# Final layer's last gate chunk and closing residual reworked to run one token half at a time

A Trainium2 kernel in raw Bass, reviewed for correctness before it was run.

## The reference

~~~python
import math
import jax, jax.numpy as jnp
from jax import lax
import numpy as np
D_MODEL = 2048
BATCH = 1
SEQ = 256
DEPTH = 2
N_MIXERS = 2
PLE_DIM = 256
CONV_K = 31
FFN_CONV_K = 3
D_FF = 5632
DIFF_HEAD_DIM = 128
DIFF_HEADS = D_MODEL // (2 * DIFF_HEAD_DIM)
Q_BLOCK = 128
N_CONV_LAYERS = (DEPTH + 1) // 2
N_ATTN_LAYERS = DEPTH // 2
RMS_EPS = 1e-6
LN_EPS = 1e-5
MASK_VALUE = -1e30
kernel_name = "hybrid_conformer_conv_diff_attn_convffn"
def rms_norm(x, g, eps=RMS_EPS):
    xf = x.astype(jnp.float32)
    y = xf * lax.rsqrt(jnp.mean(xf * xf, axis=-1, keepdims=True) + eps)
    return (y * g.astype(jnp.float32)).astype(x.dtype)
def layer_norm(x, g, b, eps=LN_EPS):
    xf = x.astype(jnp.float32)
    mu = jnp.mean(xf, axis=-1, keepdims=True)
    xc = xf - mu
    y = xc * lax.rsqrt(jnp.mean(xc * xc, axis=-1, keepdims=True) + eps)
    return (y * g.astype(jnp.float32) + b.astype(jnp.float32)).astype(x.dtype)
def causal_dwconv(x, w):
    k, c = w.shape
    return lax.conv_general_dilated(
        x, w[:, None, :].astype(x.dtype), window_strides=(1,), padding=[(k - 1, 0)],
        dimension_numbers=("NWC", "WIO", "NWC"), feature_group_count=c)
def lambda_init_fn(layer_idx):
    return 0.8 - 0.6 * math.exp(-0.3 * layer_idx)
def conformer_conv(x, w_pw1, b_pw1, w_dw, b_dw, ln_g, ln_b, w_pw2, b_pw2):
    a, g = jnp.split(x @ w_pw1 + b_pw1, 2, axis=-1)
    u = a * jax.nn.sigmoid(g)
    u = causal_dwconv(u, w_dw) + b_dw
    u = jax.nn.silu(layer_norm(u, ln_g, ln_b))
    return u @ w_pw2 + b_pw2
def diff_attention(x, w_qkv, lq1, lk1, lq2, lk2, subln_g, w_o, lambda_init):
    b, s, _ = x.shape
    q, k, v = jnp.split(x @ w_qkv, 3, axis=-1)
    q = q.reshape(b, s, DIFF_HEADS, 2, DIFF_HEAD_DIM)
    k = k.reshape(b, s, DIFF_HEADS, 2, DIFF_HEAD_DIM)
    v = v.reshape(b, s, DIFF_HEADS, 2 * DIFF_HEAD_DIM)
    f32 = jnp.float32
    lam = (jnp.exp(jnp.sum(lq1.astype(f32) * lk1.astype(f32)))
           - jnp.exp(jnp.sum(lq2.astype(f32) * lk2.astype(f32))) + lambda_init)
    nb = s // Q_BLOCK
    q_blocks = q.reshape(b, nb, Q_BLOCK, DIFF_HEADS, 2, DIFF_HEAD_DIM).transpose(1, 0, 2, 3, 4, 5)
    q_pos = jnp.arange(s).reshape(nb, Q_BLOCK)
    k_pos = jnp.arange(s)
    scale = DIFF_HEAD_DIM ** -0.5
    def attend_block(args):
        qb, qp = args
        sc = jnp.einsum("bqhcd,bkhcd->bhcqk", qb, k).astype(f32) * scale
        sc = jnp.where(qp[:, None] >= k_pos[None, :], sc, MASK_VALUE)
        pr = jax.nn.softmax(sc, axis=-1)
        wts = pr[:, :, 0] - lam * pr[:, :, 1]
        return jnp.einsum("bhqk,bkhe->bqhe", wts.astype(v.dtype), v)
    o = lax.map(attend_block, (q_blocks, q_pos))
    o = o.transpose(1, 0, 2, 3, 4).reshape(b, s, DIFF_HEADS, 2 * DIFF_HEAD_DIM)
    o = rms_norm(o, subln_g) * (1.0 - lambda_init)
    return o.reshape(b, s, D_MODEL) @ w_o
def conv_ffn(x, w_in, w_dw, w_out):
    u = causal_dwconv(x @ w_in, w_dw)
    g, up = jnp.split(u, 2, axis=-1)
    return (jax.nn.silu(g) * up) @ w_out
def per_layer_embed(h, p_i, pre_g, w_gate, b_gate, w_proj, post_g):
    gate = jax.nn.sigmoid(rms_norm(h, pre_g) @ w_gate + b_gate)
    return rms_norm(gate * (p_i @ w_proj), post_g)
def setup_inputs(seed: int = 0) -> dict:
    key = jax.random.key(seed)
    ks = jax.random.split(key, 32)
    D, F, dh = D_MODEL, D_FF, DIFF_HEAD_DIM
    na, nb = N_CONV_LAYERS, N_ATTN_LAYERS
    nrm = lambda k, shape, s: jax.random.normal(k, shape, jnp.float32) * s
    gain = lambda k, shape: 1.0 + 0.05 * jax.random.normal(k, shape, jnp.float32)
    return {
        "x": nrm(ks[0], (BATCH, SEQ, D), 1.0),
        "p": nrm(ks[1], (DEPTH, BATCH, SEQ, PLE_DIM), 1.0),
        "pre_mix_g": gain(ks[2], (DEPTH, D)),
        "post_mix_g": gain(ks[3], (DEPTH, D)),
        "conv_w_pw1": nrm(ks[4], (na, D, 2 * D), D ** -0.5),
        "conv_b_pw1": nrm(ks[5], (na, 2 * D), 0.02),
        "conv_w_dw": nrm(ks[6], (na, CONV_K, D), CONV_K ** -0.5),
        "conv_b_dw": nrm(ks[7], (na, D), 0.02),
        "conv_ln_g": gain(ks[8], (na, D)),
        "conv_ln_b": nrm(ks[9], (na, D), 0.02),
        "conv_w_pw2": nrm(ks[10], (na, D, D), D ** -0.5),
        "conv_b_pw2": nrm(ks[11], (na, D), 0.02),
        "attn_w_qkv": nrm(ks[12], (nb, D, 3 * D), D ** -0.5),
        "attn_lambda_q1": nrm(ks[13], (nb, dh), 0.1),
        "attn_lambda_k1": nrm(ks[14], (nb, dh), 0.1),
        "attn_lambda_q2": nrm(ks[15], (nb, dh), 0.1),
        "attn_lambda_k2": nrm(ks[16], (nb, dh), 0.1),
        "attn_subln_g": gain(ks[17], (nb, 2 * dh)),
        "attn_w_o": nrm(ks[18], (nb, D, D), D ** -0.5),
        "pre_ffn_g": gain(ks[19], (DEPTH, D)),
        "post_ffn_g": gain(ks[20], (DEPTH, D)),
        "ffn_w_in": nrm(ks[21], (DEPTH, D, 2 * F), D ** -0.5),
        "ffn_w_dw": nrm(ks[22], (DEPTH, FFN_CONV_K, 2 * F), FFN_CONV_K ** -0.5),
        "ffn_w_out": nrm(ks[23], (DEPTH, F, D), F ** -0.5),
        "ple_pre_g": gain(ks[24], (DEPTH, D)),
        "ple_w_gate": nrm(ks[25], (DEPTH, D, D), D ** -0.5),
        "ple_b_gate": nrm(ks[26], (DEPTH, D), 0.02),
        "ple_w_proj": nrm(ks[27], (DEPTH, PLE_DIM, D), PLE_DIM ** -0.5),
        "ple_post_g": gain(ks[28], (DEPTH, D)),
    }
def reference(x, p, pre_mix_g, post_mix_g, conv_w_pw1, conv_b_pw1, conv_w_dw, conv_b_dw,
              conv_ln_g, conv_ln_b, conv_w_pw2, conv_b_pw2, attn_w_qkv, attn_lambda_q1,
              attn_lambda_k1, attn_lambda_q2, attn_lambda_k2, attn_subln_g, attn_w_o,
              pre_ffn_g, post_ffn_g, ffn_w_in, ffn_w_dw, ffn_w_out, ple_pre_g, ple_w_gate,
              ple_b_gate, ple_w_proj, ple_post_g):
    h = x
    for i in range(DEPTH):
        hn = rms_norm(h, pre_mix_g[i])
        j = i // N_MIXERS
        if i % N_MIXERS == 0:
            y = conformer_conv(hn, conv_w_pw1[j], conv_b_pw1[j], conv_w_dw[j], conv_b_dw[j],
                               conv_ln_g[j], conv_ln_b[j], conv_w_pw2[j], conv_b_pw2[j])
        else:
            y = diff_attention(hn, attn_w_qkv[j], attn_lambda_q1[j], attn_lambda_k1[j],
                               attn_lambda_q2[j], attn_lambda_k2[j], attn_subln_g[j],
                               attn_w_o[j], lambda_init_fn(i))
        h = h + rms_norm(y, post_mix_g[i])
        f = conv_ffn(rms_norm(h, pre_ffn_g[i]), ffn_w_in[i], ffn_w_dw[i], ffn_w_out[i])
        h = h + rms_norm(f, post_ffn_g[i])
        h = h + per_layer_embed(h, p[i], ple_pre_g[i], ple_w_gate[i], ple_b_gate[i],
                                ple_w_proj[i], ple_post_g[i])
    return h
_drawn_inputs = setup_inputs
def setup_inputs(seed=0):
    import zlib
    import numpy as np
    out = dict(_drawn_inputs(seed))
    spreads = {}
    factors = {'attn_lambda_q1': 64.0,
     'attn_lambda_k1': 54.752,
     'attn_subln_g': 2.691,
     'ple_pre_g': 4.48,
     'ple_b_gate': 24.143,
     'attn_lambda_q2': 6.281,
     'attn_lambda_k2': 6.853}
    for name, (base, spread) in spreads.items():
        noise = np.random.default_rng([zlib.crc32(name.encode()), seed]).standard_normal(out[name].shape)
        drawn = base * np.exp(spread * noise) if base else spread * noise
        out[name] = __import__('jax').numpy.asarray(drawn.astype(out[name].dtype))
    for name, factor in factors.items():
        out[name] = (out[name] * factor).astype(out[name].dtype)
    return out
~~~

## The kernel before

This version passed the check below.

Parts that the change does not touch are left out, as marked.

~~~python
import math
from contextlib import ExitStack
import concourse.bass as bass
from concourse import mybir
F32 = mybir.dt.float32
F32R = mybir.dt.float32r
ALU = mybir.AluOpType
ACT = mybir.ActivationFunctionType
AX_X = mybir.AxisListType.X
P = 128
RING = 4
UNIT_KT = 2
UNIT_N = 512
PAIR_N = UNIT_N // 2
RMS_EPS = 1e-6
LN_EPS = 1e-5
MASK = -1e30
class Tally:
    def __init__(self, sem):
        self.sem, self.n, self.loop = sem, 0, None
    def mark(self, ins):
        ins.then_inc(self.sem, 1)
        self.n += 1
    def value(self):
        return self.n if self.loop is None else self.loop[0] * self.loop[1] + self.n
    def enter(self, i, per):
# ... lines 27 to 33 left out
def trunk(nc, t, out):
    D = t["x"].shape[2]
    T = t["x"].shape[1]
    FF = t["ffn_w_out"].shape[1]
    DEPTH = t["p"].shape[0]
    PLE = t["p"].shape[3]
    CK = t["conv_w_dw"].shape[1]
    FK = t["ffn_w_dw"].shape[1]
    DH = t["attn_lambda_q1"].shape[1]
    HEADS = D // (2 * DH)
    KT = D // P
    FT = FF // P
    HALVES = T // P
    NC = D // UNIT_N
    UPC = KT // UNIT_KT
    FUPC = FT // UNIT_KT
    PIECES = NC * HALVES
    assert (DH, HALVES, FK, PLE, UPC, FUPC, DEPTH) == (P, 2, 3, 2 * P, 8, 22, 2)
    LAMBDA_INIT = 0.8 - 0.6 * math.exp(-0.3 * 1)
    SCALE = DH ** -0.5
    CH_GLU, CH_FFN, CH_QK = D // PAIR_N, FF // PAIR_N, D // PAIR_N
    ACT_PAIRS = 5
    PE_TAPS = 14
    WARM_UP, WARM, MIX_WARM, END_WARM = 6, 5, (17, 13), 10
    GRING = 12
    PAIRS = 2 * CH_GLU
    SUMMED = PAIRS - 2
    SLOT_OF = (6, 10, 7, 11, 0, 4, 8, 1, 2, 3, 5, 9)
    EARLY = (2, 2)
    place, UNITS = {}, 0
    for name, units in (("pw2", NC * UPC),
                        ("up0", CH_FFN * UPC), ("down0", NC * FUPC), ("proj0", NC - EARLY[0]), ("gate0", UPC), ("gates0", (NC - 1) * UPC),
                        ("early1", EARLY[1]), ("qk", CH_QK * UPC), ("v", NC * UPC), ("wo", NC * UPC),
                        ("up1", CH_FFN * UPC), ("down1", NC * FUPC), ("proj1", NC - EARLY[1]), ("gate1", UPC), ("gates1", (NC - 1) * UPC)):
        place[name] = UNITS
        UNITS += units
    made_before, chunks = {}, 0
    for name in place:
        stage = name.rstrip("01")
        if name == "pw2" or stage in ("down", "gate", "early", "proj", "gates", "v", "wo"):
            made_before[name] = chunks
            chunks += {"gate": 1, "gates": NC - 1, "early1": EARLY[1], "proj": NC - EARLY[1]}.get(name if name == "early1" else stage, NC)
    sets_before = {"up0": 0, "qk": CH_FFN, "up1": CH_FFN + CH_QK}
    ADD = {"mix0": 0, "ffn0": 1, "ple0": 2, "mix1": 3, "ffn1": 4, "ple1": 5}
    LEFT = {"ln": 0, "ffn0": 1, "ple0": 2, "mix1": 3, "attn": 4, "ffn1": 5, "ple1": 6}
    HNORM = {"mix0": 0, "ffn0": 1, "ple0": 2, "mix1": 3, "ffn1": 4, "ple1": 5}
    ON_PE = (3, 5, 7)
    ON_DVE = tuple(n for n in range(PIECES) if n not in ON_PE)
    BLOCKS, PV_LAG = HEADS * HALVES, 6
    STEPS = BLOCKS + 2
    V_START = 2
    BPC = BLOCKS // NC
    V_POS = [V_START + a * (NC * UPC - 2 - V_START) // (STEPS - 1) for a in range(STEPS)]
    V_NEW = [b - a for a, b in zip([0] + V_POS, V_POS)]
    V_COPY = {next(a for a in range(STEPS) if V_POS[a] >= UPC * (c + 1)): c for c in range(NC - 1)}
    arena = -(-nc.sbuf_base // 32) * 32
    SLOT = 4096
    top = [arena + 4 * FT * 2 * T]
    nbytes = lambda shape: 4 * math.prod(shape[1:])
    def sb(name, shape, dt=F32):
        at = top[0]
        top[0] += -(-nbytes(shape) // 32) * 32
        return nc.alloc_sbuf_tensor_at(name, shape, dt, offset=at)
# ... lines 97 to 157 left out
    PAD = CK - 1
# ... lines 159 to 191 left out
    z_saved = [nc.dram_tensor(f"z_saved{layer}", [P, HALVES, EARLY[layer] * UNIT_N], F32, kind="Internal").ap()
               for layer in range(DEPTH)]
    ctx = ExitStack()
    with ctx:
        def sem(name):
            return ctx.enter_context(nc.semaphore(name))
        ps = ctx.enter_context(nc.psum_tensor("ps", [P, 8, UNIT_N], F32))
# ... lines 199 to 337 left out
        def _(sp):
# ... lines 339 to 424 left out
            for k, n in enumerate(ON_DVE):
                c, half, columns = piece(n)
                sp.wait_ge(h_updated, PIECES * ADD["ple1"] + k + 1)
                sp.dma_start(rows[:, half, columns], h[:, half, columns]).then_inc(out_stored, 16)
            sp.wait_ge(out_stored, 16 * PIECES)
        @block.gpsimd
        def _(pool):
            nc.gpsimd.memset(ident[:], 0.0).then_inc(pool_consts, 1)
            pool.wait_ge(pool_consts, 1)
            nc.gpsimd.affine_select(out=ident[:], in_=ident[:], compare_op=ALU.not_equal, fill=1.0, base=0,
# ... lines 435 to 444 left out
            powers = [0]
            def power(dst, src, n):
                powers[0] += 1
                pool.wait_ge(var_ready, powers[0])
                nc.gpsimd.tensor_tensor(dst, src, minus_half[:, 0:n], ALU.pow).then_inc(rstd_ready, 1)
            def load_gain(src):
                pool.dma_start(gain[:], src.partition_broadcast(P)).then_inc(gain_landed, 16)
            def load_bias(src):
                pool.dma_start(bias[:], src.partition_broadcast(P)).then_inc(bias_landed, 16)
            pool.wait_ge(pool_consts, 6)
            power(rstd[:], meansq[:], HALVES)
            pool.wait_ge(glu_used, UPC)
            load_gain(t["post_mix_g"][0])
            pool.wait_ge(cols_turned, len(groups))
            load_bias(t["conv_b_pw2"][0])
            power(rstd[:], meansq[:], HALVES)
# ... lines 461 to 463 left out
            for layer in range(DEPTH):
                if layer == 1:
# ... lines 466 to 468 left out
                    for k, n in enumerate(("q1", "k1", "q2", "k2")):
                        pool.dma_start(lam_rows[:, k], t[f"attn_lambda_{n}"][0].partition_broadcast(P)).then_inc(lam_landed, 16)
                    pool.wait_ge(h_updated, PIECES * (ADD["ple0"] + 1))
                    load_gain(t["post_mix_g"][1])
                    nc.gpsimd.memset(mask[:], 0.0).then_inc(pool_consts, 1)
# ... lines 474 to 479 left out
                    power(rstd[:], meansq[:], HALVES)
                power(rstd[:], meansq[:], HALVES)
                if layer == 0:
                    pool.wait_ge(p_turned, 2)
                    pool.dma_start(p_rows[:], rows_of_p(1)).then_inc(p_landed, 16)
                pool.wait_ge(mid_ready, CH_FFN * (layer + 1) + 1)
                load_gain(t["post_ffn_g"][layer])
                power(rstd[:], meansq[:], HALVES)
                pool.wait_ge(early_stored, 16 * (layer + 1))
                pool.wait_ge(units_used, used(place[f"down{layer}"] + NC * FUPC))
                pool.dma_start(z[:, :, 0:EARLY[layer] * UNIT_N], z_saved[layer][:]).then_inc(early_landed, 16)
                pool.wait_ge(h_updated, PIECES * (ADD[f"ffn{layer}"] + 1))
                load_gain(t["ple_post_g"][layer])
                load_bias(t["ple_b_gate"][layer])
                power(rstd[:], meansq[:], HALVES)
                power(rstd[:], meansq[:], HALVES)
        @block.scalar
        def _(act):
            act.sem_inc(stats_done, 1)
            act.sem_inc(hstats_done, 1)
            def split(i, per, first, n):
                for u in range(first, first + n):
                    act.wait_ge(landed[u % RING], plus(i, 32 * per // RING, 32 * (u // RING + 1)))
                    act.wait_ge(units_used, plus(i, per, slot_free(u)))
                    nc.scalar.copy(w_hi[:, u % RING], raw[:, u % RING]).then_inc(hi_split, 1)
            def chunk(i, per, first, post, tail=0, done=0):
                n = UPC - max(tail, 1)
                split(i, per, first + RING + done, n - done)
                post()
                split(i, per, first + RING + n, UPC - tail - n)
            def col(name, k=0):
                return cols[:, bass.ds(k + col_at[name], 1)]
            def h_squares(norm, add=None, pieces=range(PIECES)):
                for n in pieces:
                    c, half, columns = piece(n)
                    if add is None:
                        act.wait_ge(x_landed[c], 32)
                    else:
                        act.wait_ge(h_updated, PIECES * ADD[add] + n + 1)
                    act.wait_ge(hstats_done, PIECES * HNORM[norm] + n + 1)
                    nc.scalar.activation(h_sink[:], h[:, half, columns], ACT.Square,
                                         accum_out=hstat[:, half, c:c + 1]).then_inc(hstats_done, 1)
            def x_high(left, scale, kts=range(KT)):
                for kt in kts:
                    if kt % 4 == 0:
                        act.wait_ge(turned, PIECES * (LEFT[left] - 1) + kt // 2 + 2)
                    nc.scalar.activation(x[:, kt, 0], tiles[:, turned_at(left, kt)], ACT.Copy, scale=scale(kt)).then_inc(x_hi, 1)
            def y_squares(k, source, c, made):
                for half in range(HALVES):
                    made(half)
                    act.wait_ge(stats_done, k + (half + 1))
                    nc.scalar.activation(y_sink[:], source(half), ACT.Square,
                                         accum_out=stat[:, half, bass.ds(c, 1)]).then_inc(stats_done, 1)
            def new_h(add, left, scale, first):
                x_high(left, scale, range(KT // 2))
                h_squares(left, add, range(PIECES // 2))
                x_high(left, scale, range(KT // 2, KT))
                split(None, 0, first + RING, 2)
                h_squares(left, add, range(PIECES // 2, PIECES))
                split(None, 0, first + RING + 2, 2)
            def new_h_behind(add, left, scale, first, project):
                project(0)
                split(None, 0, first + 2, 1)
                project(1)
# ... lines 544 to 553 left out
                split(None, 0, first + 7, 1)
            def keep_rstd(n, bank=6):
                act.wait_ge(spread, n)
                nc.scalar.copy(rstd_all[:], ps[:, bank, 0:T]).then_inc(rstd_all_ready, 1)
            def keep_columns(some):
                for g in some:
                    _, rows, of, first = groups[g]
                    act.wait_ge(cols_turned, g + 1 if g < 2 else len(groups))
                    dst = {"cols": cols, "conv": wconv}[of]
                    bank, at = column_bank(g)
                    nc.scalar.copy(dst[:, first:first + rows], ps[:, bank, at:at + rows]).then_inc(cols_ready, 1)
            keep_columns(range(1))
            h_squares("mix0", pieces=range(PIECES - HALVES))
# ... lines 567 to 571 left out
            nc.scalar.copy(p_32[:], ps[:, 4].rearrange("p (k t) -> p k t", t=T)).then_inc(p_copied, 1)
            act.wait_ge(cols_ready, len(groups))
            def gate_of(p):
                c, q = divmod(p, 2)
# ... lines 576 to 579 left out
                else:
                    act.wait_ge(glu_scaled, p + 1)
                    source = glu[:, 2 + q]
                nc.scalar.activation(glu_gate[:, q], source, ACT.Sigmoid, bias=col("conv_b_pw1", KT + p)).then_inc(gates_ready, 1)
            def square(p):
                if p < 2:
# ... lines 586 to 662 left out
            for layer in range(DEPTH):
# ... lines 664 to 745 left out
                def up_chunk(i, c, s):
# ... lines 747 to 749 left out
                    split(i, per, first + 2 * RING, RING)
                    act.wait_ge(units_used, plus(i, per, used(first + UPC)))
                    act.wait_ge(mid_ready, c + (layer * CH_FFN + 1))
                    nc.scalar.copy(ext[:, :, FK - 1:], ps[:, 4 * s:4 * s + 4, T:2 * T]).then_inc(low_copied, 1)
# ... lines 754 to 765 left out
                    ahead(3)
                with act.Fori(0, CH_FFN // 2) as i:
                    for s in range(2):
                        up_chunk(i, i * 2 + s, s)
                def down_chunk(i, c, cc, last):
                    per, first = 2 * FUPC, place[f"down{layer}"] + FUPC * (c if i is None else cc)
                    split(i, per, first + 2 * RING, FUPC - RING - 1)
                    y_squares(c * HALVES + PIECES * ADD[f"ffn{layer}"], lambda half: ps[:, c * HALVES + half], c,
                              lambda half: wait_chunk(act, f"down{layer}", c, half, plus(i, per, used(first + FUPC))))
                    split(i, per, first + FUPC + RING - 1, 1 if last else 1 + RING)
                with act.Fori(0, NC // 2 - 1) as i:
                    for cc in range(2):
                        down_chunk(i, i * 2 + cc, cc, False)
                down_chunk(None, NC - 2, 0, False)
                down_chunk(None, NC - 1, 1, True)
                def sigmoid(c):
                    for half in range(HALVES):
                        act.wait_ge(biased, c * HALVES + (HALVES * NC * (layer + 1) + half + 1))
                        nc.scalar.activation(sig[:, half], sig[:, half], ACT.Sigmoid).then_inc(sig_done, 1)
                def squares(c):
                    y_squares(c * HALVES + PIECES * ADD[f"ple{layer}"],
                              lambda half: z[:, half, bass.ds(c * UNIT_N, UNIT_N)], c,
                              lambda half: act.wait_ge(z_done, c * HALVES + (PIECES * layer + half + 1)))
                def project(c):
                    act.wait_ge(units_used, used(place[f"proj{layer}"] + c - EARLY[layer] + 1))
                    b = 2 * (c % 2)
                    nc.scalar.copy(z[:, :, UNIT_N * c:UNIT_N * (c + 1)], ps[:, b:b + 2]).then_inc(proj_ready, 1)
                gain_of = lambda kt: col("ple_pre_g", layer * KT + kt)
                first = place[f"gate{layer}"]
                new_h_behind(f"ffn{layer}", f"ple{layer}", gain_of, first, lambda c: project(EARLY[layer] + c))
                if layer == 0:
                    p_high(2)
                def gate(i, c, tail=0):
                    def post():
                        sigmoid(c)
                        squares(c)
                    chunk(i, UPC, place[f"gates{layer}"] + (0 if i is not None else UPC * (c - 1)), post, tail)
                def first_post():
                    sigmoid(0)
                    squares(0)
                chunk(None, 0, first, first_post, done=RING)
                last = layer + 1 == DEPTH
                with act.Fori(0, NC - 1 - last) as i:
                    gate(i, i + 1)
                if last:
                    gate(None, NC - 1, tail=RING)
                    for k, n in enumerate(ON_PE):
                        _, half, columns = piece(n)
                        act.wait_ge(sums_made, k + 1)
                        nc.scalar.copy(h[:, half, columns], ps[:, k]).then_inc(sums_kept, 1)
                        act.wait_ge(sums_kept, k + 1)
                        act.dma_start(out[0].rearrange("(h p) n -> p h n", p=P)[:, half, columns],
                                      h[:, half, columns]).then_inc(out_stored, 16)
        @block.vector
        def _(dve):
            dve.sem_inc(split_done, RING)
            dve.sem_inc(set_free, 2)
            dve.sem_inc(mid_ready, 1)
            step = Tally(dve_step)
            stats = [0]
            def split(i, per, first, n):
                for u in range(first, first + n):
                    dve.wait_ge(hi_split, plus(i, per, u + 1))
                    dve.wait_ge(units_used, plus(i, per, slot_free(u)))
                    nc.vector.tensor_tensor(w_lo[:, u % RING], raw[:, u % RING], w_hi[:, u % RING].bitcast(F32),
                                            ALU.subtract).then_inc(split_done, 1)
            def chunk(i, first, post, last=False, done=0):
                split(i, UPC, first + RING + done, UPC - 1 - done)
                post()
# ... lines 835 to 838 left out
            def inverse_root(partial, count):
                stats[0] += 1
                step.mark(nc.vector.tensor_reduce(ssum[:], partial[:], AX_X, ALU.add))
                dve.wait_ge(dve_step, step.value())
                nc.vector.tensor_scalar(meansq[:], ssum[:], 1.0 / count, RMS_EPS, ALU.mult, ALU.add).then_inc(var_ready, 1)
            def x_low(left, scale, kts=range(KT)):
                for kt in kts:
                    if kt % 2 == 0:
                        dve.wait_ge(x_hi, KT * LEFT[left] + kt + 2)
                    nc.vector.scalar_tensor_tensor(x[:, kt, 1], tiles[:, turned_at(left, kt)], scale(kt), x[:, kt, 0].bitcast(F32),
                                                   ALU.mult, ALU.subtract).then_inc(x_ready, 1)
            def times_gain(k, c, piece_of, last=False, kept=None, moved=y_moved):
                for half in range(HALVES):
                    dve.wait_ge(stats_done, k + (half + 2))
                    if last and half == HALVES - 1:
                        inverse_root(stat, D)
# ... lines 855 to 857 left out
                    else:
                        nc.vector.tensor_tensor(kept(half), part, gain[:, bass.ds(c * UNIT_N, UNIT_N)], ALU.mult).then_inc(moved, 1)
            def residual(source, pieces):
                for n in pieces:
                    c, half, columns = piece(n)
                    nc.vector.scalar_tensor_tensor(h[:, half, columns], source(c, half), rstd[:, half:half + 1],
                                                   h[:, half, columns], ALU.mult, ALU.add).then_inc(h_updated, 1)
            def new_h(source, left, scale, first):
                dve.wait_ge(dve_step, step.value())
                dve.wait_ge(rstd_ready, stats[0])
                residual(source, range(PIECES // 2))
                x_low(left, scale, range(KT // 2))
# ... lines 870 to 875 left out
                split(None, 0, first + RING + 2, 2)
                dve.wait_ge(rstd_ready, stats[0])
            def new_h_behind(source, left, scale, first):
                dve.wait_ge(dve_step, step.value())
                dve.wait_ge(rstd_ready, stats[0])
                residual(source, range(PIECES // 2))
                x_low(left, scale, range(0, 4))
# ... lines 883 to 1081 left out
            for layer in range(DEPTH):
# ... lines 1083 to 1195 left out
                def up_chunk(i, c, s):
# ... lines 1197 to 1213 left out
                    ahead(0)
                    dve.wait_ge(first_tap, number)
                    step.mark(taps(1))
                    dve.wait_ge(dve_step, step.value())
                    taps(2).then_inc(taps_done, 1)
                    ahead(1)
                    dve.wait_ge(silu_done, number)
                    nc.vector.tensor_tensor(prod[:], sil[:], acc[:, 2:4], ALU.mult).then_inc(prod_done, 1)
                    ahead(2)
                    dve.wait_ge(mid_hi, number)
                    nc.vector.tensor_tensor(mid[:, bass.ds(c * 2, 2), 1], prod[:], mid[:, bass.ds(c * 2, 2), 0].bitcast(F32),
                                            ALU.subtract).then_inc(mid_ready, 1)
                    ahead(3)
                dve.wait_ge(rstd_all_ready, (2, 4)[layer])
                with dve.Fori(0, CH_FFN // 2) as i:
# ... lines 1229 to 1231 left out
                    step.leave(CH_FFN // 2)
                def down_chunk(i, c, cc, last):
                    per, first = 2 * FUPC, place[f"down{layer}"] + FUPC * (c if i is None else cc)
                    split(i, per, first + 2 * RING, FUPC - RING - 1)
                    dve.wait_ge(gain_landed, 16 * (ADD[f"ffn{layer}"] + 1))
                    times_gain(c * HALVES + PIECES * ADD[f"ffn{layer}"], c, lambda half: ps[:, c * HALVES + half], last,
                               lambda half: y_kept[:, bass.ds(c * HALVES + half, 1)].rearrange("p a n -> p (a n)"))
# ... lines 1239 to 1250 left out
                if layer == 0:
                    p_low(2)
                def gate_post(i, c):
                    def made(half):
                        if i is None and not c:
                            wait_chunk(dve, f"gate{layer}", 0, half, used(place[f"gate{layer}"] + UPC))
                        else:
                            end = place[f"gates{layer}"] + UPC * (c if i is None else 1)
                            wait_chunk(dve, f"gates{layer}", c - 1, half, plus(i, UPC, used(end)))
                    if i is not None or c:
                        dve.wait_ge(z_done, c * HALVES + PIECES * layer)
                    if i is None and not c:
                        dve.wait_ge(bias_landed, 16 * (layer + 2))
                        dve.wait_ge(gain_landed, 16 * (ADD[f"ple{layer}"] + 1))
                    add_bias(c, made, lambda half: ps[:, c * HALVES + half], lambda half: sig[:, half],
                             lambda half: rstd[:, half:half + 1])
                    dve.wait_ge(proj_ready, projected(layer, NC))
                    dve.wait_ge(early_landed, 16 * (layer + 1))
                    for half in range(HALVES):
                        dve.wait_ge(sig_done, c * HALVES + (PIECES * layer + half + 1))
                        part = z[:, half, bass.ds(c * UNIT_N, UNIT_N)]
                        nc.vector.tensor_tensor(part, part, sig[:, half], ALU.mult).then_inc(z_done, 1)
                    times_gain(c * HALVES + PIECES * ADD[f"ple{layer}"], c,
                               lambda half: z[:, half, bass.ds(c * UNIT_N, UNIT_N)], i is None and c == NC - 1)
                last = layer + 1 == DEPTH
                chunk(None, first, lambda: gate_post(None, 0), done=RING)
                with dve.Fori(0, NC - 2) as i:
                    step.enter(i, HALVES)
                    chunk(i, place[f"gates{layer}"], lambda: gate_post(i, i + 1))
                    step.leave(NC - 2)
                if not last:
                    chunk(None, place[f"gates{layer}"] + UPC * (NC - 2), lambda: gate_post(None, NC - 1), True)
                else:
                    split(None, 0, place[f"gates{layer}"] + UPC * (NC - 2) + RING, UPC - RING)
                    gate_post(None, NC - 1)
                    dve.wait_ge(dve_step, step.value())
                    dve.wait_ge(rstd_ready, stats[0])
                    rstd_diagonals()
                    residual(z_pieces, ON_DVE)
        @block.tensor
        def _(pe):
            pe.sem_inc(units_used, RING)
            mm = nc.tensor.matmul
            def turn(n_before, chunks):
                for c in chunks:
                    pe.wait_ge(hn_ready, n_before + HALVES * (c + 1))
                    for half in range(HALVES):
                        for kt in range(4 * c, 4 * c + 4):
                            ins = nc.tensor.transpose(tiles[:, kt, P * half:P * (half + 1)], hn[:, half, P * kt:P * (kt + 1)], ident[:])
                    ins.then_inc(turned, HALVES)
            def turn_h(add, chunks):
                left = {"ffn0": "ple0", "ffn1": "ple1"}.get(add)
                for c in chunks:
                    for n in range(4 * HALVES):
                        half, kt = (0, n) if n < 4 else (1, n - 4)
                        kt += 4 * c
                        if n == 0:
                            pe.wait_ge(h_updated, PIECES * ADD[add] + HALVES * c + 1)
                        if n == 2:
                            pe.wait_ge(h_updated, PIECES * ADD[add] + HALVES * (c + 1))
                        ins = nc.tensor.transpose(tiles[:, turned_at(left, kt), P * half:P * (half + 1)], h[:, half, P * kt:P * (kt + 1)], ident[:])
                    ins.then_inc(turned, HALVES)
            def spread_statistic(bank, n):
                pe.wait_ge(diag_ready, 2 * n)
                for half in range(HALVES):
                    ins = mm(ps[:, bank, P * half:P * (half + 1)], ones[:], diag[:, half], start=True, stop=True)
                ins.then_inc(spread, 1)
            def feature_chunk(i, per, name, s, c, left, n, between=None):
                def product(j, blocks):
                    u = place[name] + n * UPC + j
                    pe.wait_ge(split_done, plus(i, per, is_split(u)))
                    for q in range(UNIT_KT):
                        kt = UNIT_KT * j + q
# ... lines 1324 to 1334 left out
                    pe.wait_ge(x_ready, KT * LEFT[left] + 4)
                    for j in range(early):
                        product(j, (0, 1))
                for j in range(UPC):
                    if i is None and n == 0:
                        pe.wait_ge(x_ready, KT * LEFT[left] + max(2 * j + 2, KT // 2))
                    product(j, (2, 3) if j < early else (0, 1, 2, 3)).then_inc(units_used, 1)
                    if between is not None:
                        between(j)
            def feature_stage(name, left, chunks, between):
                feature_chunk(None, 0, name, 0, 0, left, 0, between)
                with pe.Fori(0, chunks // 2 - 1) as i:
                    for n in (1, 2):
                        feature_chunk(i, 2 * UPC, name, n % 2, i * 2 + n, left, n)
                feature_chunk(None, 0, name, 1, chunks - 1, left, chunks - 1)
            def token_unit(u, bank, kts, operand, start, stop, between=lambda: None):
                for half in range(HALVES):
                    for q, kt in enumerate(kts):
                        hi, lo = (operand[:, kt, a, P * half:P * (half + 1)] for a in range(2))
                        first, last = start and q == 0, stop and q == UNIT_KT - 1
                        mm(bank(half), hi, w_hi[:, u % RING, q], start=first, stop=False)
                        mm(bank(half), hi, w_lo[:, u % RING, q], start=False, stop=False)
                        ins = mm(bank(half), lo, w_hi[:, u % RING, q], start=False, stop=last)
                    if stop and half == 0:
                        ins.then_inc(half_made, 1)
                    if half == 0:
                        between()
                ins.then_inc(units_used, 1)
            def token_chunk(i, first, bank, left=None, between=lambda j: None, start_with=4):
                for j in range(UPC):
                    u = first + j
                    if left is not None:
                        pe.wait_ge(x_ready, KT * LEFT[left] + max(2 * j + 2, start_with))
                    pe.wait_ge(split_done, plus(i, UPC, is_split(u)))
                    token_unit(u, bank, (2 * j, 2 * j + 1), x, j == 0, j == UPC - 1)
                    between(j)
            def token_stage(name, left, start_with=4):
                with pe.Fori(0, NC) as i:
                    token_chunk(i, place[name], lambda half: ps[:, i * HALVES + half], left, start_with=start_with)
            def turn_columns(some):
                for g in some:
                    _, rows, _, _ = groups[g]
                    bank, at = column_bank(g)
                    ins = nc.tensor.transpose(ps[:, bank, at:at + rows], const_rows[0:rows, g], ident[0:rows, 0:rows])
                    ins.then_inc(cols_turned, 1)
            def turn_x(c):
# ... lines 1381 to 1383 left out
                for kt in range(4 * c, 4 * c + 4):
# ... lines 1385 to 1387 left out
                    if kt % 2 == 1:
                        ins.then_inc(x_turned, 1)
            def glu_unit(c, j, blocks, source):
                u = UPC * c + j
                if c == 0 and 0 in blocks:
# ... lines 1393 to 1400 left out
                return ins
            def keep_warm(n, bank):
                for _ in range(n):
                    mm(ps[:, bank, 0:P], ident[:], ident[:], start=True, stop=True)
            pe.wait_ge(pool_consts, 2)
            keep_warm(WARM_UP, 2)
            pe.wait_ge(consts_landed["first"], 16 * len(groups[0][0]))
            turn_columns(range(1))
            turn_x(0)
            for j in range(UPC):
                pe.wait_ge(x32_ready, UNIT_KT * (j + 1))
                ins = glu_unit(0, j, (0, 2), x32)
                if j in (0, 2, 4):
                    turn_x(j // 2 + 1)
                if j == 3:
                    pe.wait_ge(consts_landed["second"], 16 * len(groups[1][0]))
                    turn_columns(range(1, 2))
            ins.then_inc(first_half, 1)
            pe.wait_ge(cols_ready, 2)
            for j in range(UPC):
# ... lines 1421 to 1424 left out
                if j == 1:
                    pe.wait_ge(consts_landed["pool"], 16 * (n_parts - len(groups[0][0]) - len(groups[1][0])))
                    turn_columns(range(2, len(groups)))
                    pe.wait_ge(rstd_all_ready, 1)
# ... lines 1429 to 1500 left out
            for layer in range(DEPTH):
# ... lines 1502 to 1597 left out
                with pe.Fori(0, NC // 2) as i:
                    for cc in range(2):
                        for j in range(FUPC):
                            u = place[f"down{layer}"] + cc * FUPC + j
                            if cc == 0:
                                pe.wait_ge(mid_ready, CH_FFN * layer + j + 2)
                            pe.wait_ge(split_done, i * (2 * FUPC) + is_split(u))
                            token_unit(u, lambda half: ps[:, i * 4 + (2 * cc + half)], (2 * j, 2 * j + 1), mid, j == 0, j == FUPC - 1)
                def project(c, between=lambda: None):
                    u = place[f"proj{layer}"] + c - EARLY[layer]
                    pe.wait_ge(split_done, is_split(u))
                    pe.wait_ge(y_moved, PIECES * layer + 2 * (c % 2) + 2)
                    token_unit(u, lambda half: ps[:, 2 * (c % 2) + half], (0, 1), p_x, True, True, between)
                project(2)
                project(3, lambda: turn_h(f"ffn{layer}", range(1)))
                turn_h(f"ffn{layer}", range(1, NC // 2))
                pe.wait_ge(proj_ready, projected(layer, 3))
                keep_warm(WARM, 0)
                def rest_of_h(j):
                    if j == 2:
                        pe.wait_ge(proj_ready, projected(layer, NC))
                        turn_h(f"ffn{layer}", range(NC // 2, NC))
                    if j == 5 and layer == 0:
                        turn_p(1)
                token_chunk(None, place[f"gate{layer}"], lambda half: ps[:, half], f"ple{layer}", rest_of_h)
                if layer == 0:
                    pe.wait_ge(p_ready, 3)
                with pe.Fori(0, NC - 1) as i:
                    token_chunk(i, place[f"gates{layer}"], lambda half: ps[:, (i + 1) * HALVES + half])
            for k, n in enumerate(ON_PE):
                _, half, columns = piece(n)
                mm(ps[:, k], ident[:], h[:, half, columns], start=True, stop=False)
            keep_warm(END_WARM, len(ON_PE))
            pe.wait_ge(diag_ready, 12)
            for k, n in enumerate(ON_PE):
                _, half, columns = piece(n)
                mm(ps[:, k], diag[:, half], z[:, half, columns], start=False, stop=True).then_inc(sums_made, 1)
_INS = ["x", "p", "pre_mix_g", "post_mix_g", "conv_w_pw1", "conv_b_pw1", "conv_w_dw", "conv_b_dw", "conv_ln_g",
        "conv_ln_b", "conv_w_pw2", "conv_b_pw2", "attn_w_qkv", "attn_lambda_q1", "attn_lambda_k1",
        "attn_lambda_q2", "attn_lambda_k2", "attn_subln_g", "attn_w_o", "pre_ffn_g", "post_ffn_g", "ffn_w_in",
        "ffn_w_dw", "ffn_w_out", "ple_pre_g", "ple_w_gate", "ple_b_gate", "ple_w_proj", "ple_post_g"]
def kernel(**inputs):
    import numpy as np
    import concourse.bacc as bacc
    from concourse.bass_utils import run_bass_kernel_spmd
    nc = bacc.Bacc("TRN2", target_bir_lowering=False, num_devices=1)
    arrays, tensors = {}, {}
    for name in _INS:
        a = np.ascontiguousarray(inputs[name])
        arrays[f"in_{name}"] = a
        tensors[name] = nc.dram_tensor(f"in_{name}", a.shape, mybir.dt.from_np(a.dtype), kind="ExternalInput").ap()
    out = nc.dram_tensor("out", inputs["x"].shape, F32, kind="ExternalOutput").ap()
# ... lines 1650 to 1653 left out
~~~

## The change

The change shortens the tail of the kernel by finishing the last gate chunk and the closing post-norm separately for each half of the tokens. The tensor engine completes half 0 of the last four weight units before half 1. The other engines can then gate, square, take the inverse root and start adding half 0 while half 1 is still being multiplied. The eight output pieces are redistributed between the tensor and vector engines so that half 0 pieces go first. The last chunk's gained product goes into `sig` instead of back into `z`, so the gain multiply need not wait for the squares.

~~~diff
--- before.py
+++ after.py
@@ -76,10 +76,10 @@
     sets_before = {"up0": 0, "qk": CH_FFN, "up1": CH_FFN + CH_QK}
     ADD = {"mix0": 0, "ffn0": 1, "ple0": 2, "mix1": 3, "ffn1": 4, "ple1": 5}
     LEFT = {"ln": 0, "ffn0": 1, "ple0": 2, "mix1": 3, "attn": 4, "ffn1": 5, "ple1": 6}
     HNORM = {"mix0": 0, "ffn0": 1, "ple0": 2, "mix1": 3, "ffn1": 4, "ple1": 5}
-    ON_PE = (3, 5, 7)
-    ON_DVE = tuple(n for n in range(PIECES) if n not in ON_PE)
+    ON_PE = (0, 2, 1)
+    ON_DVE = (4, 6, 3, 5, 7)
     BLOCKS, PV_LAG = HEADS * HALVES, 6
     STEPS = BLOCKS + 2
     V_START = 2
     BPC = BLOCKS // NC
@@ -491,9 +491,13 @@
                 pool.wait_ge(h_updated, PIECES * (ADD[f"ffn{layer}"] + 1))
                 load_gain(t["ple_post_g"][layer])
                 load_bias(t["ple_b_gate"][layer])
                 power(rstd[:], meansq[:], HALVES)
-                power(rstd[:], meansq[:], HALVES)
+                if layer + 1 < DEPTH:
+                    power(rstd[:], meansq[:], HALVES)
+                else:
+                    for half in range(HALVES):
+                        power(rstd[:, half:half + 1], meansq[:, half:half + 1], 1)
         @block.scalar
         def _(act):
             act.sem_inc(stats_done, 1)
             act.sem_inc(hstats_done, 1)
@@ -523,10 +527,10 @@
                 for kt in kts:
                     if kt % 4 == 0:
                         act.wait_ge(turned, PIECES * (LEFT[left] - 1) + kt // 2 + 2)
                     nc.scalar.activation(x[:, kt, 0], tiles[:, turned_at(left, kt)], ACT.Copy, scale=scale(kt)).then_inc(x_hi, 1)
-            def y_squares(k, source, c, made):
-                for half in range(HALVES):
+            def y_squares(k, source, c, made, halves=range(HALVES)):
+                for half in halves:
                     made(half)
                     act.wait_ge(stats_done, k + (half + 1))
                     nc.scalar.activation(y_sink[:], source(half), ACT.Square,
                                          accum_out=stat[:, half, bass.ds(c, 1)]).then_inc(stats_done, 1)
@@ -777,16 +781,16 @@
                     for cc in range(2):
                         down_chunk(i, i * 2 + cc, cc, False)
                 down_chunk(None, NC - 2, 0, False)
                 down_chunk(None, NC - 1, 1, True)
-                def sigmoid(c):
-                    for half in range(HALVES):
+                def sigmoid(c, halves=range(HALVES)):
+                    for half in halves:
                         act.wait_ge(biased, c * HALVES + (HALVES * NC * (layer + 1) + half + 1))
                         nc.scalar.activation(sig[:, half], sig[:, half], ACT.Sigmoid).then_inc(sig_done, 1)
-                def squares(c):
+                def squares(c, halves=range(HALVES)):
                     y_squares(c * HALVES + PIECES * ADD[f"ple{layer}"],
                               lambda half: z[:, half, bass.ds(c * UNIT_N, UNIT_N)], c,
-                              lambda half: act.wait_ge(z_done, c * HALVES + (PIECES * layer + half + 1)))
+                              lambda half: act.wait_ge(z_done, c * HALVES + (PIECES * layer + half + 1)), halves)
                 def project(c):
                     act.wait_ge(units_used, used(place[f"proj{layer}"] + c - EARLY[layer] + 1))
                     b = 2 * (c % 2)
                     nc.scalar.copy(z[:, :, UNIT_N * c:UNIT_N * (c + 1)], ps[:, b:b + 2]).then_inc(proj_ready, 1)
@@ -794,22 +798,25 @@
                 first = place[f"gate{layer}"]
                 new_h_behind(f"ffn{layer}", f"ple{layer}", gain_of, first, lambda c: project(EARLY[layer] + c))
                 if layer == 0:
                     p_high(2)
-                def gate(i, c, tail=0):
+                def gate(i, c):
                     def post():
                         sigmoid(c)
                         squares(c)
-                    chunk(i, UPC, place[f"gates{layer}"] + (0 if i is not None else UPC * (c - 1)), post, tail)
+                    chunk(i, UPC, place[f"gates{layer}"], post)
                 def first_post():
                     sigmoid(0)
                     squares(0)
                 chunk(None, 0, first, first_post, done=RING)
                 last = layer + 1 == DEPTH
                 with act.Fori(0, NC - 1 - last) as i:
                     gate(i, i + 1)
                 if last:
-                    gate(None, NC - 1, tail=RING)
+                    split(None, 0, place[f"gates{layer}"] + UPC * (NC - 2) + RING, UPC - RING)
+                    for half in range(HALVES):
+                        sigmoid(NC - 1, (half,))
+                        squares(NC - 1, (half,))
                     for k, n in enumerate(ON_PE):
                         _, half, columns = piece(n)
                         act.wait_ge(sums_made, k + 1)
                         nc.scalar.copy(h[:, half, columns], ps[:, k]).then_inc(sums_kept, 1)
@@ -1281,13 +1288,36 @@
                 if not last:
                     chunk(None, place[f"gates{layer}"] + UPC * (NC - 2), lambda: gate_post(None, NC - 1), True)
                 else:
                     split(None, 0, place[f"gates{layer}"] + UPC * (NC - 2) + RING, UPC - RING)
-                    gate_post(None, NC - 1)
-                    dve.wait_ge(dve_step, step.value())
-                    dve.wait_ge(rstd_ready, stats[0])
-                    rstd_diagonals()
-                    residual(z_pieces, ON_DVE)
+                    last_piece = lambda c, half: sig[:, half] if c == NC - 1 else z_pieces(c, half)
+                    dve.wait_ge(z_done, (NC - 1) * HALVES + PIECES * layer)
+                    def gated_half(half, meanwhile):
+                        columns = slice(UNIT_N * (NC - 1), UNIT_N * NC)
+                        wait_chunk(dve, f"gates{layer}", NC - 2, half, used(place[f"gates{layer}"] + UPC * (NC - 1)))
+                        nc.vector.scalar_tensor_tensor(sig[:, half], ps[:, (NC - 1) * HALVES + half], rstd[:, half:half + 1],
+                                                       bias[:, columns], ALU.mult, ALU.add).then_inc(biased, 1)
+                        meanwhile()
+                        number = (NC - 1) * HALVES + PIECES * layer + half + 1
+                        dve.wait_ge(sig_done, number)
+                        nc.vector.tensor_tensor(z[:, half, columns], z[:, half, columns], sig[:, half], ALU.mult).then_inc(z_done, 1)
+                        dve.wait_ge(z_done, number)
+                        step.mark(nc.vector.tensor_tensor(sig[:, half], z[:, half, columns], gain[:, columns], ALU.mult))
+                        dve.wait_ge(stats_done, (NC - 1) * HALVES + PIECES * ADD[f"ple{layer}"] + half + 2)
+                        stats[0] += 1
+                        step.mark(nc.vector.tensor_reduce(ssum[:, half:half + 1], stat[:, half:half + 1], AX_X, ALU.add))
+                        dve.wait_ge(dve_step, step.value())
+                        nc.vector.tensor_scalar(meansq[:, half:half + 1], ssum[:, half:half + 1], 1.0 / D, RMS_EPS,
+                                                ALU.mult, ALU.add).then_inc(var_ready, 1)
+                    def root_of(half):
+                        dve.wait_ge(rstd_ready, stats[0])
+                        nc.vector.tensor_scalar(diag[:, half], ident[:], rstd[:, half:half + 1], None, ALU.mult).then_inc(diag_ready, 1)
+                    gated_half(0, lambda: None)
+                    root_of(0)
+                    residual(last_piece, ON_DVE[0:1])
+                    gated_half(1, lambda: residual(last_piece, ON_DVE[1:2]))
+                    root_of(1)
+                    residual(last_piece, ON_DVE[2:])
         @block.tensor
         def _(pe):
             pe.sem_inc(units_used, RING)
             mm = nc.tensor.matmul
@@ -1346,21 +1376,23 @@
                 with pe.Fori(0, chunks // 2 - 1) as i:
                     for n in (1, 2):
                         feature_chunk(i, 2 * UPC, name, n % 2, i * 2 + n, left, n)
                 feature_chunk(None, 0, name, 1, chunks - 1, left, chunks - 1)
+            def half_unit(u, bank, kts, operand, start, stop, half):
+                for q, kt in enumerate(kts):
+                    hi, lo = (operand[:, kt, a, P * half:P * (half + 1)] for a in range(2))
+                    first, last = start and q == 0, stop and q == UNIT_KT - 1
+                    mm(bank(half), hi, w_hi[:, u % RING, q], start=first, stop=False)
+                    mm(bank(half), hi, w_lo[:, u % RING, q], start=False, stop=False)
+                    ins = mm(bank(half), lo, w_hi[:, u % RING, q], start=False, stop=last)
+                if half == 1:
+                    ins.then_inc(units_used, 1)
+                elif stop:
+                    ins.then_inc(half_made, 1)
             def token_unit(u, bank, kts, operand, start, stop, between=lambda: None):
-                for half in range(HALVES):
-                    for q, kt in enumerate(kts):
-                        hi, lo = (operand[:, kt, a, P * half:P * (half + 1)] for a in range(2))
-                        first, last = start and q == 0, stop and q == UNIT_KT - 1
-                        mm(bank(half), hi, w_hi[:, u % RING, q], start=first, stop=False)
-                        mm(bank(half), hi, w_lo[:, u % RING, q], start=False, stop=False)
-                        ins = mm(bank(half), lo, w_hi[:, u % RING, q], start=False, stop=last)
-                    if stop and half == 0:
-                        ins.then_inc(half_made, 1)
-                    if half == 0:
-                        between()
-                ins.then_inc(units_used, 1)
+                half_unit(u, bank, kts, operand, start, stop, 0)
+                between()
+                half_unit(u, bank, kts, operand, start, stop, 1)
             def token_chunk(i, first, bank, left=None, between=lambda j: None, start_with=4):
                 for j in range(UPC):
                     u = first + j
                     if left is not None:
@@ -1621,17 +1653,26 @@
                         turn_p(1)
                 token_chunk(None, place[f"gate{layer}"], lambda half: ps[:, half], f"ple{layer}", rest_of_h)
                 if layer == 0:
                     pe.wait_ge(p_ready, 3)
-                with pe.Fori(0, NC - 1) as i:
+                last = int(layer + 1 == DEPTH)
+                with pe.Fori(0, NC - 1 - last) as i:
                     token_chunk(i, place[f"gates{layer}"], lambda half: ps[:, (i + 1) * HALVES + half])
+            first = place[f"gates{DEPTH - 1}"] + UPC * (NC - 2)
+            bank = lambda half: ps[:, (NC - 1) * HALVES + half]
+            for j in range(UPC - RING):
+                pe.wait_ge(split_done, is_split(first + j))
+                token_unit(first + j, bank, (2 * j, 2 * j + 1), x, j == 0, False)
+            for half in range(HALVES):
+                for j in range(UPC - RING, UPC):
+                    pe.wait_ge(split_done, is_split(first + j))
+                    half_unit(first + j, bank, (2 * j, 2 * j + 1), x, False, j == UPC - 1, half)
             for k, n in enumerate(ON_PE):
                 _, half, columns = piece(n)
                 mm(ps[:, k], ident[:], h[:, half, columns], start=True, stop=False)
-            keep_warm(END_WARM, len(ON_PE))
-            pe.wait_ge(diag_ready, 12)
-            for k, n in enumerate(ON_PE):
-                _, half, columns = piece(n)
+                if half == 1:
+                    keep_warm(END_WARM, len(ON_PE))
+                pe.wait_ge(diag_ready, 11 + half)
                 mm(ps[:, k], diag[:, half], z[:, half, columns], start=False, stop=True).then_inc(sums_made, 1)
 _INS = ["x", "p", "pre_mix_g", "post_mix_g", "conv_w_pw1", "conv_b_pw1", "conv_w_dw", "conv_b_dw", "conv_ln_g",
         "conv_ln_b", "conv_w_pw2", "conv_b_pw2", "attn_w_qkv", "attn_lambda_q1", "attn_lambda_k1",
         "attn_lambda_q2", "attn_lambda_k2", "attn_subln_g", "attn_w_o", "pre_ffn_g", "post_ffn_g", "ffn_w_in",
~~~

## The check

The check is the build for the chip, then a run in the instruction-level simulator with its race detector on. The run must end, and the outputs must be finite and agree with the reference within bounds. The ways it can end:

A. it passes
B. a data race: two accesses to the same memory (SBUF, PSUM or DRAM) that nothing orders, a PSUM bank conflict among them
C. a semaphore race: a wait that different increments can meet, or an increment or clear that is not ordered with a wait and can change what the wait sees
D. deadlock or hang: instructions wait on each other for ever, whether the build finds the cycle, the simulator stops, or the run times out
E. NaN or inf turns up in an output or on the way
F. wrong values: finite, but they differ from the reference by more than the check allows
G. a read of memory that was never written or still holds another tile's data, or an access out of bounds
H. the build refuses the kernel: no space, an operand or instruction that the hardware rules do not allow, or a check of the builder such as low-precision accumulation
I. the chip stops the program with an error

## The review, before the run

Numbers used: NC=4, HALVES=2, UPC=8, RING=4, PIECES=8. Piece n is chunk n//2, half n%2, which fits the waits in `turn_h`. `gates1` has 24 units, and the last chunk is units +16..+23.

**Weight ring on the tensor engine.** Units +16..+19 run through `token_unit`, both halves. Units +20..+23 then run half 0 four times and half 1 four times, so four units must be resident together. RING is 4, and unit +23 needs only the slot of +19, which is fully used by then. `units_used` rises only at half 1, so no slot is released while half 1 still needs it. No later unit is waiting for a slot, so there is no cycle.

**`half_made` and `units_used`.** `half_unit` increments `half_made` once, at j=7 half 0, and `units_used` once per unit. These are the old totals. The vector waits use index `NC - 2` and `used(place + UPC * (NC - 1))`, which are the old `c - 1` and `end` at c=3. `token_unit` for all other stages is the same sequence, with `between()` still after half 0.

**Loop trips.** The tensor loop for layer 1 drops to two trips and the third chunk is unrolled into banks 6 and 7. The scalar engine's explicit `split` covers +20..+23, exactly what `tail=RING` gave.

**PSUM.** The vector engine reads bank 6 while half 1 goes to bank 7. Closing sums use banks 0–2 and `keep_warm` uses bank 3. The vector engine read banks 0–3 before it split the last units, and the tensor engine waits on `split_done` for those.

**Handshake per half.**
- `biased`: one increment per half, as before.
- `sig_done` and `z_done`: the wait is 6+8+half+1, the old value.
- `stats_done`: the scalar engine waits for 47+half and raises it to 48+half. The vector engine waits for 48+half.
- Scalar order is now sigmoid 0, squares 0, sigmoid 1, squares 1. The vector engine finishes half 0 before biasing half 1, so the orders agree.

**`rstd` reuse.** This was the main hazard, because half 1 still needs the pre-norm root after half 0 gets its post-norm root. The pool engine now writes `rstd[:, half:half + 1]` only, and its half 1 power waits for the second `var_ready`. That increment follows the half 1 bias read in vector order. `stats[0]` and `powers[0]` both advance twice.

**`sig` as the gained piece.** The old `sig` is read by the `z` multiply, and `z_done` is awaited before the overwrite. `dve_step` is awaited before any residual reads `sig`. `last_piece` takes `sig` for c=3 only. `ON_PE = (0, 2, 1)` holds no c=3 piece, so the tensor engine never reads the ungained `z` columns.

**Output pieces.** (0,2,1) and (4,6,3,5,7) cover 0..7 once. Residual order is 4, then 6, then 3,5,7, matching the `h_updated` waits 41..45 on the store queue. `out_stored` still reaches 128. Scalar writes to `h` touch pieces 0, 2, 1, each after its own `sums_made`; the tensor engine's next read is another piece.

**`diag`.** The old wait for 12 implies 10 before the final pair. One increment per half gives 11 and 12, matching `11 + half`. The previous readers of `diag` finished before the `rstd_all_ready` wait in layer 1.

**Shapes.** `stat[:, half:half + 1]` is [P,1,4] and reduces to [P,1]. The mean still divides by D. `minus_half[:, 0:1]` fits the one-column power. All four `stat` columns of a half are written before its reduce.

**Dropped waits.** The waits on `proj_ready`, `early_landed`, `gain_landed` and `bias_landed` were already met by the same vector queue at c=0.

The place that deserves the least trust is the `diag_ready` count, because the body of `rstd_diagonals` is not shown. A different increment pattern there would shift 11 and 12. The old waits `2 * n` and 12 support the reading above.

Chances: A 89%, B 4%, C 1%, D 2%, E 0.5%, F 2%, G 0.5%, H 1%, I 0%.

Forecast: A.

## The result

The version passed the check. It also gave the right result on a Trainium2 chip.

## Which parts matter

Each of these was run through the same check:

- the change without its part at lines 1625 to 1633 (from `with pe.Fori(0, NC - 1) as i:`) of the kernel before: passed the check

## Why

The version passed the check and gave the right result on a Trainium2 chip. The reasons below come from reading the code. The runs confirm the whole and one partial form.

**Weight ring, RING = 4.** The last chunk is units +16 to +23 of `gates1`. Units +16 to +19 go through `token_unit`, so both halves finish and `units_used` rises for each. Units +20 to +23 then run half 0 four times before half 1, so all four must be resident at once. Unit +23 takes the slot of +19, which is already free.

Splitting five units, from +19, would deadlock. In tensor code order, the wait for `is_split` of +23 in half 0 would stand before half 1 of +19. The scalar and vector `split` of +23 would wait on `units_used` for that later half 1.

**The two roots in `rstd`.** Half 1's bias step multiplies by the pre-norm root in `rstd[:, 1:2]`, after half 0 has already asked for its post-norm root. The pool engine now writes `rstd[:, half:half + 1]` only. Its half 1 power waits for the second `var_ready`. That increment comes after `sig_done` for half 1, which the scalar engine raises only after `biased`, so the read has completed.

With the old two-column `power`, the pool would have rewritten column 1 on the first `var_ready`, from a `meansq[:, 1:2]` that half 1 had not yet updated; the `rstd_ready` wait in `root_of(0)` orders that write before half 1's bias read. The second `rstd_ready` would never have come, so the vector engine would have stopped in `root_of(1)`.

**`sig` as the gained piece.** The `z` multiply reads `sig`. `dve.wait_ge(z_done, number)` follows it, and only then is `sig` overwritten. `dve_step` is awaited before any residual reads the new value. The scalar squares read `z`, which is not written again, so the gain product need not wait for them. `last_piece` chooses `sig` only for c = 3. A chunk 3 piece in `ON_PE` would have given wrong values, because the tensor engine reads `z`; (0, 2, 1) holds none.

**`diag`.** `root_of` raises `diag_ready` once per half, to 11 and 12 given 10 before. The tensor engine waits for `11 + half`. Pieces 0 and 2 are half 0 and piece 1 is half 1, so each closing product waits for its own diagonal.

**Closing sums.** Each sum's group opens with `start=True` and closes before the next sum's opens. `keep_warm` uses bank 3, apart from the sum in bank 2 that is open then. The scalar copy overwrites piece `ON_PE[k]` of `h` only after `sums_made` reaches k + 1.

**Outputs.** `ON_PE` and `ON_DVE` cover 0 to 7 once, so `out_stored` reaches 16 × 8.

**The partial run.** With the old tensor tail (three trips, all three sums opened first, then a wait for `diag_ready` 12), the change also passed. The per-half work on the other engines therefore passes the check without the new matmul order. The new matmul order with the old work on the other engines was not run.

No timing is shown, so nothing here settles whether the tail became shorter. The slips above were not run.

## On a chip

This version also gave the right result on a Trainium2 chip, so its values are confirmed there for at least that run. One good run does not by itself prove every ordering. The Trainium skill's page on VectorE notes that a same-engine read after write with no wait can be stale, and the new tail's waits on `z_done` and `dve_step` cover those cases by the code; `rstd_ready` orders the pool engine's write of the root before the vector engine reads it.

## The review in hindsight

The forecast of A was right. The deciding step was the treatment of `rstd`: the review called it "the main hazard, because half 1 still needs the pre-norm root after half 0 gets its post-norm root". It closed this with the one-column write and with the position of the second `var_ready` after the half 1 bias read. The ring argument, "four units must be resident together. RING is 4", was another place where a count off by one would have hung the program, and it was worked out with unit numbers.

The review put its least trust in the `diag_ready` count and inferred 10 before the final pair from the old waits `2 * n` and 12. The pass agrees with that total.

One step is stated more briefly than the rest. "That increment follows the half 1 bias read in vector order" rests on the order of the Vector instructions, and the increment is on a Vector compute instruction behind the bias read, so it covers that read. A second chain is `biased`, then the sigmoid, then `sig_done`, which also shows that the read has completed before `var_ready` can rise. The conclusion is unchanged.

## What to carry to other kernels

When a two-half step is split so that one half runs ahead, list every small shared buffer that holds one value per half, and check that the early half's writer no longer touches the late half's column. Count the ring slots that must stay resident when units are walked twice; the units held open must not exceed the ring, or a release sits behind a wait that needs it. Recount each semaphore per half, and check that any result moved to a new buffer is read from there by every consumer. On the Vector engine, the Trainium skill's page on VectorE warns that a dependent read right after a write can be stale without a wait, even on the same engine.
